# A change to a kernel

A Trainium2 kernel in Tile. Each change is traced through the code before it is run; then its result is given, and at the end why.

## The inputs

From the reference program:

~~~python
D_MODEL = 1024
BATCH = 1
SEQ = 512
DEPTH = 2
GRID_W = 64
CTX_LEN = 256
QBLOCK = 128
ROPE_THETA = 10000.0
NORM_EPS = 1e-6
NEG_INF = -1e30
DIFF_HEADS = 4
DIFF_QK_DIM = 32
DIFF_V_DIM = 64
SWA_Q_HEADS = 4
SWA_KV_HEADS = 2
SWA_HEAD_DIM = 64
WINDOW = 128
MLA_HEADS = 4
MLA_Q_RANK = 192
MLA_KV_RANK = 128
MLA_NOPE_DIM = 64
MLA_ROPE_DIM = 32
MLA_V_DIM = 64
GQA_Q_HEADS = 4
GQA_KV_HEADS = 2
GQA_HEAD_DIM = 64
FFN_DIM = 2816
CONV_WIDTH = 3
N_MOD = 6
DIFF_COLS = 4 * DIFF_HEADS * DIFF_QK_DIM + DIFF_HEADS * DIFF_V_DIM
SWA_COLS = (SWA_Q_HEADS + 2 * SWA_KV_HEADS) * SWA_HEAD_DIM
MLA_COLS = MLA_Q_RANK + MLA_KV_RANK + MLA_ROPE_DIM
GQA_COLS = (GQA_Q_HEADS + 2 * GQA_KV_HEADS) * GQA_HEAD_DIM
IN_COLS = DIFF_COLS + SWA_COLS + MLA_COLS + GQA_COLS
MIX_WIDTH = (DIFF_HEADS * DIFF_V_DIM + SWA_Q_HEADS * SWA_HEAD_DIM
             + MLA_HEADS * MLA_V_DIM + GQA_Q_HEADS * GQA_HEAD_DIM)
kernel_name = "hybrid_head_group_diffusion_trunk"
def setup_inputs(seed: int = 0) -> dict:
    key = jax.random.key(seed)
    keys = iter(jax.random.split(key, 32))
    L, D = DEPTH, D_MODEL
    def normal(shape, scale):
        return jax.random.normal(next(keys), shape, jnp.float32) * scale
    def gain(shape):
        return 1.0 + normal(shape, 0.05)
    return {
        "x": normal((BATCH, SEQ, D), 1.0),
        "c": normal((BATCH, D), 1.0),
        "ctx": normal((BATCH, CTX_LEN, D), 1.0),
        "c_ctx": normal((D,), 1.0),
        "w_mod": normal((L, D, N_MOD * D), 0.5 * D ** -0.5),
        "b_mod": normal((L, N_MOD * D), 0.01),
        "g_mix_pre": gain((L, D)),
        "g_mix_post": gain((L, D)),
        "g_ffn_pre": gain((L, D)),
        "g_ffn_post": gain((L, D)),
        "w_in": normal((L, D, IN_COLS), D ** -0.5),
        "diff_lam_q1": normal((L, DIFF_QK_DIM), 0.1),
        "diff_lam_k1": normal((L, DIFF_QK_DIM), 0.1),
        "diff_lam_q2": normal((L, DIFF_QK_DIM), 0.1),
        "diff_lam_k2": normal((L, DIFF_QK_DIM), 0.1),
        "diff_g_sub": gain((L, DIFF_V_DIM)),
        "swa_sink": normal((L, SWA_Q_HEADS), 1.0),
        "mla_g_q": gain((L, MLA_Q_RANK)),
        "mla_g_kv": gain((L, MLA_KV_RANK)),
        "mla_w_uq": normal((L, MLA_Q_RANK, MLA_HEADS * (MLA_NOPE_DIM + MLA_ROPE_DIM)), MLA_Q_RANK ** -0.5),
        "mla_w_ukv": normal((L, MLA_KV_RANK, MLA_HEADS * (MLA_NOPE_DIM + MLA_V_DIM)), MLA_KV_RANK ** -0.5),
        "gqa_g_q": gain((L, GQA_HEAD_DIM)),
        "gqa_g_k": gain((L, GQA_HEAD_DIM)),
        "w_out": normal((L, MIX_WIDTH, D), MIX_WIDTH ** -0.5),
        "ffn_w_up": normal((L, D, 2 * FFN_DIM), D ** -0.5),
        "ffn_conv_w": normal((L, CONV_WIDTH, 2 * FFN_DIM), CONV_WIDTH ** -0.5),
        "ffn_conv_b": normal((L, 2 * FFN_DIM), 0.01),
        "ffn_w_down": normal((L, FFN_DIM, D), FFN_DIM ** -0.5),
    }
def setup_inputs(seed=0):
    import zlib
    import numpy as np
    out = dict(_drawn_inputs(seed))
    spreads = {}
    factors = {'g_mix_pre': 2.896,
     'g_ffn_post': 2.824,
     'diff_lam_k1': 3.392,
     'diff_lam_q2': 6.309,
     'diff_lam_k2': 8.0,
     'diff_g_sub': 13.042,
     'swa_sink': 64.0,
     'mla_g_q': 8.0,
     'mla_g_kv': 6.954,
     'gqa_g_q': 8.0,
     'gqa_g_k': 8.0,
     'ffn_conv_b': 8.0}
    for name, (base, spread) in spreads.items():
        noise = np.random.default_rng([zlib.crc32(name.encode()), seed]).standard_normal(out[name].shape)
        drawn = base * np.exp(spread * noise) if base else spread * noise
        out[name] = jnp.asarray(drawn.astype(out[name].dtype))
    for name, factor in factors.items():
        out[name] = (out[name] * factor).astype(out[name].dtype)
    return out
~~~

## The kernel

This version passes the check below. Parts that the changes do not touch are left out, as marked.

~~~python
import math
from contextlib import ExitStack
import numpy as np
import concourse.bacc as bacc
import concourse.bass as bass
import concourse.tile as tile
from concourse import mybir
from concourse.bass_utils import run_bass_kernel_spmd
F32 = mybir.dt.float32
F32R = mybir.dt.float32r
AF = mybir.ActivationFunctionType
ALU = mybir.AluOpType
AX = mybir.AxisListType
PSUM = bass.MemoryType.PSUM
DRAM = bass.MemoryType.DRAM
P = 128
D = 1024
KD = D // P
S = 512
C = 256
T = S + C
GAP = 2
L = 2
FFN = 2816
NF = FFN // P
# ... lines 26 to 39 left out
def _in_cols():
# ... lines 41 to 57 left out
    vs = list(range(o1 + 384, o1 + 512)) + list(range(o3 + 384, o3 + 512))
# ... lines 59 to 73 left out
PC_LAYER = {}
# ... lines 75 to 80 left out
def _tables():
    pos = np.arange(S)
# ... lines 83 to 108 left out
def host_arrays(inp):
    f = {k: np.asarray(v) for k, v in inp.items()}
# ... lines 111 to 113 left out
    a["cv"] = np.broadcast_to(np.stack([f["c"][0], f["c_ctx"]])[None], (P, 2, D))
    tiles, (vd, vs) = _in_cols()
    wi = f["w_in"]
    a["win"] = np.stack([_ktiles(_take(wi, t)) for t in tiles], 1)
    a["winv"] = np.stack([_ktiles(_take(wi, t)) for t in (vd, vs)], 1)
    a["xn"] = np.concatenate([f["x"][0], f["ctx"][0]], 0).reshape(T // P, P, D)
    a["ct"] = np.stack([f["c"][0], f["c_ctx"]], 1).reshape(KD, P, 2).transpose(1, 0, 2)
    wm = f["w_mod"][0][:, :2 * D].reshape(KD, P, 2, 4, 256).transpose(3, 1, 0, 2, 4)
    a["wm0"] = wm[:, :, :, ::-1].reshape(4, P, KD, 512)
    wk = f["w_mod"][0].reshape(D, 6, D)[:, [2, 4, 3]].reshape(KD, P, 6, 512)
    a["wmk"] = wk.transpose(2, 1, 0, 3)
    a["wmod"] = f["w_mod"].reshape(L, D, 6, KD, P).transpose(0, 2, 3, 4, 1)
# ... lines 126 to 133 left out
    a["wout"] = f["w_out"].reshape(L, KD, P, D)
    a["wup"] = _ktiles(f["ffn_w_up"].reshape(L, D, 2 * NF, P).transpose(0, 2, 1, 3))
    a["wdn"] = f["ffn_w_down"].reshape(L, NF, P, D)
# ... lines 137 to 142 left out
    for l in range(L):
# ... lines 144 to 150 left out
        put("cb", l, _col(f["ffn_conv_b"][l]))
        put("gsub", l, f["diff_g_sub"][l][r % 64])
        put("gq", l, f["gqa_g_q"][l][d64])
        put("gk", l, f["gqa_g_k"][l][d64])
        mq = np.ones((P, 2), np.float32)
        mq[:, 0] = f["mla_g_q"][l][:128]
        mq[:64, 1] = f["mla_g_q"][l][128:]
        put("mq", l, mq)
        put("mkv", l, f["mla_g_kv"][l])
        put("sink", l, np.broadcast_to(f["swa_sink"][l][None], (P, 4)))
    a["pc"] = pc
    lam = np.stack([f["diff_lam_q1"], f["diff_lam_k1"], f["diff_lam_q2"], f["diff_lam_k2"]], 1)
    a["lam"] = np.broadcast_to(lam[None], (P,) + lam.shape)
    a["rope"], a["mask"], a["sel"] = _tables()
    a["ident"] = np.eye(P, dtype=np.float32)
    return {k: np.ascontiguousarray(v) for k, v in a.items()}
def _rot_cols_mla():
    out = []
    for half in range(2):
        for h in range(4):
            for ax in range(2):
                for i in range(8):
                    out.append(h * 96 + ax * 16 + half * 8 + i)
    return out
I32 = mybir.dt.int32
PB, PP = (5, 5), (3, 3)
ORDER = ("DQ0 DK0 Vd DQ1 late SK d0 ahead mask DK1 + SQ0 d1 GK Vs + d2 s0 + d3 GQ1 SQ1 + GQ0 s1 + s2 lam g0 + "
# ... lines 178 to 183 stand in the diff
        self.c = [pool.tile([P, KD, C + GAP], F32R, tag="hc", name="hc") for _ in range(2)]
    def seg(self, part, k, o, n):
        return self.x[part][:, k, o:o + n] if o < S else self.c[part][:, k, GAP + o - S:GAP + o - S + n]
    def gapped(self, part, k):
        return self.c[part][:, k]
class Prog:
    def __init__(self, tc, I, out, dump=None):
        self.tc, self.nc, self.I, self.out = tc, tc.nc, I, out
        self.dump = dump or {}
        self.ps = {}
    def pcc(self, l, name, j=0, n=1):
        o, _ = PC_LAYER[name]
        return self.pc[l][:, o + j:o + j + n]
    def split(self, src, hi, lo, eng):
        self.nc.scalar.activation(out=hi, in_=src, func=AF.Copy)
        n = src.shape[-1]
        step = 256 if eng is self.nc.gpsimd and len(src.shape) == 2 else n
        for o in range(0, n, step):
            c = slice(o, min(n, o + step)) if step < n else slice(None)
            a, b, d = (src[:, c], hi[:, c], lo[:, c]) if step < n else (src, hi, lo)
            eng.tensor_tensor(out=d, in0=a, in1=b.bitcast(F32), op=ALU.subtract)
    def weights(self, src, cols, pool=None, tags=("wh", "wl"), bufs=2, eng=None, raw="wr"):
        nc = self.nc
        raw = (self.wp if raw == "wr" else pool).tile([P, 1024], F32, tag=raw, bufs=3 if raw == "wr" else 2, name="wr")
        self.gate = nc.sync.dma_start(out=raw[:, :cols], in_=src)
        hi = (pool or self.wp).tile([P, 1024], F32R, tag=tags[0], bufs=bufs, name="wh")
        lo = (pool or self.wp).tile([P, 1024], F32R, tag=tags[1], bufs=bufs, name="wl")
        self.split(raw[:, :cols], hi[:, :cols], lo[:, :cols], eng or nc.gpsimd)
        return hi, lo
    def mm3(self, ps, lh, ll, rh, rl, first, last):
        mm = self.nc.tensor.matmul
        mm(ps, lh, rh, start=first, stop=False)
        mm(ps, lh, rl, start=False, stop=False)
        mm(ps, ll, rh, start=False, stop=last)
    def bank(self, tag):
        return self.ps[tag][0].tile([P, 512], F32, tag=tag, bufs=self.ps[tag][1], name=tag)
    def psum(self, st, name, **tags):
        p = st.enter_context(self.tc.tile_pool(name=name, bufs=1, space=PSUM, reuse_waits="tile"))
        self.ps.update({k: (p, v) for k, v in tags.items()})
    def wide(self, name, tag="A"):
        p, n = self.ps[tag]
        return p.tile([P, 1024], F32, tag=tag, bufs=n, name=name)
    def rsqrt(self, ss, n, inv):
        nc = self.nc
        v, y, w = (self.sp.tile([P, 12], F32, tag=t, bufs=2, name=t)[:, :n] for t in ("rs_v", "rs_y", "rs_w"))
        nc.vector.tensor_scalar(out=v, in0=ss, scalar1=inv, scalar2=EPS, op0=ALU.mult, op1=ALU.add)
        nc.vector.tensor_scalar(out=y.bitcast(I32), in0=v.bitcast(I32), scalar1=-0.5, scalar2=float(0x5F3759DF),
                                op0=ALU.mult, op1=ALU.add)
        nc.vector.tensor_scalar(out=v, in0=v, scalar1=-0.5, scalar2=None, op0=ALU.mult)
        for _ in range(3):
            if n == 1:
                nc.vector.scalar_tensor_tensor(out=w, in0=y, scalar=y, in1=v, op0=ALU.mult, op1=ALU.mult)
            else:
                nc.vector.tensor_tensor(out=w, in0=y, in1=y, op=ALU.mult)
                nc.vector.tensor_tensor(out=w, in0=w, in1=v, op=ALU.mult)
            nc.vector.scalar_tensor_tensor(out=y, in0=w, scalar=1.5, in1=y, op0=ALU.add, op1=ALU.mult)
        return y
    def bcast(self, cols, nt, tag):
        ps = self.bank(tag)
# ... lines 243 to 245 left out
    def run(self):
        tc, nc, I = self.tc, self.nc, self.I
        with ExitStack() as st:
            cp = st.enter_context(tc.tile_pool(name="const", bufs=1))
# ... lines 250 to 253 left out
            self.wp = st.enter_context(tc.tile_pool(name="wp", bufs=2))
            self.hp = st.enter_context(tc.tile_pool(name="hp", bufs=2))
            self.sp = st.enter_context(tc.tile_pool(name="small", bufs=2))
            self.dp = st.enter_context(tc.tile_pool(name="dram", bufs=1, space=DRAM))
            self.xs = self.dp.tile([T // P, P, D], F32, name="xs")
            self.ys = [self.dp.tile([KD, P, T], F32, name=f"ys{l}") for l in range(L)]
# ... lines 260 to 262 left out
    def layer(self, l, h):
        self.l, self.nb = l, PB[l]
        tc = self.tc
        tiles = [0, 1, 2, 3] if l == L - 1 else [4, 5, 0, 1, 2, 3]
        with ExitStack() as st:
            with tc.tile_pool(name=f"mixa{l}", bufs=1, reuse_waits="tile") as ma:
                with ExitStack() as s2:
                    self.psum(s2, f"psM{l}", A=2, pj=1, po=1, tp=2)
                    self.mq = s2.enter_context(tc.tile_pool(name=f"mixp{l}", bufs=1, reuse_waits="tile"))
                    if l == 0:
                        with tc.tile_pool(name="pre", bufs=1, reuse_waits="tile") as fp:
                            h = self.start(ma, fp)
                    self.mix(l, h, P * len(tiles), ma)
                self.psum(st, f"psD{l}", dn=2)
                with ExitStack() as s2:
                    self.psum(s2, f"psT{l}", tr=4)
                    h, up = self.wout(l, tiles, ma, s2.enter_context(tc.tile_pool(name=f"wo{l}", bufs=1, reuse_waits="tile")))
            with tc.tile_pool(name=f"ffn{l}", bufs=1, reuse_waits="tile") as fp:
                return self.ffn_main(l, tiles, fp, h, up)
    def start(self, ma, fp):
        nc, I, cp = self.nc, self.I, self.cp
# ... lines 284 to 312 left out
        def norm(o, n):
# ... lines 314 to 322 left out
            rs = self.rsqrt(ss[:, :n // P], n // P, 1.0 / D)
# ... lines 324 to 335 left out
        for c in range(4):
# ... lines 337 to 353 left out
            for k in (2 * c, 2 * c + 1):
                shift(k, 0, S)
            if c < 2:
                with self.tc.issue_after(self.gate.ins):
                    ws.append(self.weights(I["win"][0, (DQ0, DK0)[c]].rearrange("p k c -> p (k c)"), KD * P))
            if c == 1:
                norm(S, C)
        for k in range(KD):
            shift(k, S, C)
        self.early = ws
        return h
    def late(self):
        nc, I, cp = self.nc, self.I, self.cp
# ... lines 367 to 369 left out
        nc.sync.dma_start(out=self.sel, in_=I["sel"])
        self.lamv = cp.tile([P, L, 4, 32], F32, name="lamv")
        nc.sync.dma_start(out=self.lamv, in_=I["lam"])
        for l in range(1, L):
            nc.sync.dma_start(out=self.pc[l], in_=I["pc"][l])
        self.lam, self.gsub = [], []
        self.lams(0)
    def dump_hl(self, name, h, n):
        o = self.dump[name]
        for k in range(KD):
            for x in range(2):
                for a, b in ((0, S), (S, C)):
                    self.nc.gpsimd.dma_start(out=o[x * D + k * P:x * D + (k + 1) * P, a:a + b], in_=h.seg(x, k, a, b).bitcast(F32))
    def lams(self, l):
# ... lines 384 to 386 left out
        nc.vector.tensor_tensor(out=pr, in0=self.lamv[:, l, 0:4:2, :], in1=self.lamv[:, l, 1:4:2, :], op=ALU.mult)
        s = self.sp.tile([P, 2], F32, tag="ls", bufs=1, name="ls")
        nc.vector.tensor_reduce(out=s, in_=pr, axis=AX.X, op=ALU.add)
        nc.scalar.activation(out=s, in_=s, func=AF.Exp)
        lam = cp.tile([P, 1], F32, name=f"lam{l}")
        nc.vector.tensor_tensor(out=lam, in0=s[:, 0:1], in1=s[:, 1:2], op=ALU.subtract)
        nc.vector.tensor_scalar(out=lam, in0=lam, scalar1=li, scalar2=None, op0=ALU.add)
        self.lam.append(lam)
        g = cp.tile([P, 1], F32, name=f"gs{l}")
        nc.vector.tensor_scalar(out=g, in0=self.pcc(l, "gsub"), scalar1=1.0 - li, scalar2=None, op0=ALU.mult)
        self.gsub.append(g)
    def cond(self, fp):
        cb = [fp.tile([P, D], F32, name=f"cb{v}") for v in range(2)]
        for v in range(2):
            self.nc.sync.dma_start(out=cb[v], in_=self.I["cv"][:, v])
            self.nc.scalar.activation(out=cb[v], in_=cb[v], func=AF.Silu)
        return cb
    def mod_steps(self, fp, blocks, cb, bufs):
        nc = self.nc
        queue, todo = [], list(blocks)
        def load():
            if todo:
                raw = fp.tile([P, D], F32, tag="wm", bufs=bufs, name="wm")
                l, ch, f, _ = key = todo.pop(0)
                nc.sync.dma_start(out=raw, in_=self.I["wmod"][l, ch, f])
                queue.append((key, raw))
        def go():
            if not queue:
                return
            (l, ch, f, vs), raw = queue.pop(0)
            for v in vs:
                j = raw if v == vs[-1] else fp.tile([P, D], mybir.dt.bfloat16, tag="junk", bufs=1, name="junk")
                nc.vector.scalar_tensor_tensor(out=j, in0=raw, scalar=1.0, in1=cb[v], op0=ALU.mult, op1=ALU.mult,
                                               accum_out=self.mods[l][:, ch, f, v:v + 1])
            load()
            if f == KD - 1:
                m = self.mods[l][:, ch, :, 0:len(vs)]
                nc.vector.tensor_tensor(out=m, in0=m, in1=self.pcc(l, "bm", ch * KD, KD).unsqueeze(2).to_broadcast([P, KD, len(vs)]), op=ALU.add)
        for _ in range(bufs - 1):
            load()
        return go
    def mod_load(self, i, x):
        w = self.mq.tile([P, 4, 512], F32, tag="wk", bufs=2, name="wk")
        self.nc.sync.dma_start(out=w, in_=self.I["wmk"][i, :, 4 * x:4 * x + 4])
        return w
    def mod_rows(self, ps, w, x):
        for j in range(4):
            self.nc.tensor.matmul(ps[32 * j:32 * j + 32], self.ctz[:, 4 * x + j], w[:, j], start=x == 0, stop=x == 1, tile_position=(0, 32 * j))
    def mod_cols(self, ps, pool, tag):
        nc = self.nc
        row = pool.tile([P, 512], F32, tag="row", bufs=1, name="row")
        nc.scalar.activation(out=row, in_=ps, func=AF.Copy)
        mt = self.bank(tag)
        for j in range(4):
            nc.tensor.matmul(mt[:, 2 * j:2 * j + 2], row[:, j * P:(j + 1) * P], self.fold[:, 0:2], start=True, stop=True)
        return mt
    def mod_chunk(self, i, ws):
        ps = self.bank("tp")
        for x in range(2):
            self.mod_rows(ps, ws[x], x)
        mt = self.mod_cols(ps, self.mq, "tp")
        ch, f = (2, 4, 3)[i // 2], i % 2 * 4
# ... lines 449 to 455 stand in the diff
    def gates(self, l, kind, t, cg, pool, bufs):
        nc = self.nc
        v = t >= 4
        if v not in cg:
            c = self.sp.tile([P, KD], F32, tag="gate", bufs=2, name="gate")
            nc.vector.tensor_tensor(out=c, in0=self.mods[l][:, 2 if kind == "mix" else 5, :, int(v)],
                                    in1=self.pcc(l, "gmo" if kind == "mix" else "gfo", 0, KD), op=ALU.mult)
            dg = pool.tile([P, D], F32, tag="dgs", bufs=1, name="dgs").rearrange("p (k f) -> p k f", k=KD)
            nc.gpsimd.tensor_tensor(out=dg, in0=self.ident.unsqueeze(1).to_broadcast([P, KD, P]),
                                    in1=c.unsqueeze(2).to_broadcast([P, KD, P]), op=ALU.mult)
            cg[v] = pool.tile([P, D], F32, tag="cg", bufs=bufs, name="cg")
            for i in range(2):
                ps = self.bank("tr")
                nc.tensor.matmul(ps, self.onesp, dg[:, 4 * i:4 * i + 4].rearrange("p k f -> p (k f)"), start=True, stop=True)
                nc.scalar.activation(out=cg[v][:, i * 512:(i + 1) * 512], in_=ps, func=AF.Copy)
        return cg[v]
    def coefs(self, l, kind, tiles):
        c0, out = (0 if kind == "mix" else 3), {}
        for v in ((1, 0) if tiles[0] >= 4 else (0,)):
            sc = self.sp.tile([P, KD], F32, tag="coef", bufs=2, name="coef")
            self.nc.vector.scalar_tensor_tensor(out=sc, in0=self.mods[l][:, c0 + 1, :, v], scalar=1.0,
                                                in1=self.pcc(l, "gmp" if kind == "mix" else "gfp", 0, KD), op0=ALU.add, op1=ALU.mult)
            out[v] = (sc, self.mods[l][:, c0, :, v])
        return out
    def post_norm(self, y, cg, xsrc, dst, pool, eng):
        nc = self.nc
# ... lines 482 to 493 stand in the diff
        sc, sh = coef
        o = t * P if t < 4 else GAP + (t - 4) * P
        hi, lo = (a[:, :, o:o + P] for a in (h.x if t < 4 else h.c))
        for i in (0, 4):
            ps = self.bank("tr")
            m = pool.tile([P, 4, P], F32, tag="m", bufs=2, name="m")
            for k in range(4):
                nc.tensor.transpose(ps[:, k * P:(k + 1) * P], x[:, (i + k) * P:(i + k + 1) * P], self.ident)
            for k in range(4):
                src, a, b = ps[:, k * P:(k + 1) * P], sc[:, i + k:i + k + 1], sh[:, i + k:i + k + 1]
                if i:
                    nc.vector.tensor_scalar(out=m[:, k], in0=src, scalar1=a, scalar2=b, op0=ALU.mult, op1=ALU.add)
                else:
                    nc.scalar.activation(out=m[:, k], in_=src, func=AF.Identity, bias=b, scale=a)
            self.split(m, hi[:, i:i + 4], lo[:, i:i + 4], nc.vector if i else nc.gpsimd)
    def proj(self, l, m, h, n, mp, early=False, scale=1.0, sq=None):
        nc = self.nc
        hi, lo = self.early.pop(0) if early and self.early else self.weights(self.I["win"][l, m].rearrange("p k c -> p (k c)"), KD * P)
        wide = self.wide("pw") if early else None
        p = self.mq.tile([P, T], F32, tag="p", bufs=PP[self.l], name="p")
        for o, w in (((S, C), (0, S)) if l else ((0, S), (S, C))):
            if o >= n:
                continue
            ps = (self.bank("tp") if o else wide[:, :w]) if early else self.bank("pj")
            for k in range(KD):
                self.mm3(ps[:, :w], hi[:, k * P:(k + 1) * P], lo[:, k * P:(k + 1) * P],
                         h.seg(0, k, o, w), h.seg(1, k, o, w), k == 0, k == KD - 1)
            nc.scalar.activation(out=p[:, o:o + w], in_=ps[:, :w], func=AF.Copy if isinstance(scale, float) else AF.Identity, scale=scale)
# ... lines 522 to 524 left out
    def rope(self, p, tab, mp, rows=None):
        nc = self.nc
        ct, st = (self.ropet[:, 0], self.ropet[:, 1]) if tab == 64 else (self.ropet[:, 2], self.ropet[:, 3])
        u = self.mq.tile([P, T], F32, tag="u", bufs=1, name="u")[:, :S]
        if rows is None:
            nc.vector.tensor_tensor(out=u[0:64], in0=p[64:128, :S], in1=st[64:128], op=ALU.mult)
            nc.vector.tensor_tensor(out=u[64:128], in0=p[0:64, :S], in1=st[0:64], op=ALU.mult)
            a, b = 0, 128
        else:
            nc.vector.tensor_tensor(out=u[64:96], in0=p[96:128, :S], in1=st[96:128], op=ALU.mult)
            nc.vector.scalar_tensor_tensor(out=u[96:128], in0=p[64:96, :S], scalar=-1.0, in1=st[64:96], op0=ALU.mult, op1=ALU.mult)
            a, b = 64, 128
        nc.gpsimd.tensor_tensor(out=p[a:b, :S], in0=p[a:b, :S], in1=ct[a:b], op=ALU.mult)
        nc.vector.tensor_tensor(out=p[a:b, :S], in0=p[a:b, :S], in1=u[a:b], op=ALU.add)
    def hilo(self, p, n, mp, a=0, b=P):
        f = self.mq.tile([P, 2, T], F32R, tag="f", bufs=2, name="f")
        self.split(p[a:b, :n], f[a:b, 0, :n], f[a:b, 1, :n], self.nc.gpsimd)
        return f
    def scratch(self):
        return self.dp.tile([2, P, T], F32, tag="sc", bufs=16, name="sc")
    def op(self, mp):
        return mp.tile([P, 2, T], F32R, tag="op", bufs=4, name="op")
    def headnorm(self, p, n, g, selcol, mp, pattern, tag, ut):
        nc = self.nc
        nt = n // P
        sq = self.mb.tile([P, T], F32, tag=ut, bufs=self.nb, name="sq")
# ... lines 551 to 554 left out
        rs = self.rsqrt(ss[:, :2 * nt], 2 * nt, 1.0 / 64)
        self.spread(p, n, rs, g, pattern, mp, tag, ut)
    def spread(self, p, n, rs, g, pattern, mp, tag, ut):
        nc = self.nc
        nt = n // P
        le = (self.mq if ut == "u" else self.mb).tile([P, T], F32, tag=ut, bufs=1 if ut == "u" else self.nb, name="le")
        if pattern == 32:
            nc.gpsimd.tensor_copy(le[:, :n].rearrange("p (t x h j) -> p t x h j", x=2, h=2, j=32),
                                  rs.rearrange("p (t h) -> p t h", h=2).unsqueeze(2).unsqueeze(4).to_broadcast([P, nt, 2, 2, 32]))
        else:
            nc.gpsimd.tensor_copy(le[:, :n].rearrange("p (t j) -> p t j", j=64), rs.unsqueeze(2).to_broadcast([P, 2 * nt, 64]))
        for o, w in ((0, S), (S, C)):
            if o < n:
                rb = self.bcast(lambda t: le[:, o + t * P:o + (t + 1) * P], w // P, tag)
                nc.vector.scalar_tensor_tensor(out=p[:, o:o + w], in0=p[:, o:o + w], scalar=g, in1=rb[:, :w], op0=ALU.mult, op1=ALU.mult)
    def fullnorm(self, p, n, rs, g):
        for o, w in ((0, S), (S, C)):
            if o < n:
                rb = self.bcast(lambda t: rs[:, o // P + t:o // P + t + 1].to_broadcast([P, P]), w // P, "pj")
                self.nc.vector.scalar_tensor_tensor(out=p[:, o:o + w], in0=p[:, o:o + w], scalar=g, in1=rb[:, :w], op0=ALU.mult, op1=ALU.mult)
    def vweights(self, l, j):
        return [self.weights(self.I["winv"][l, j][:, 4 * i:4 * i + 4].rearrange("p k c -> p (k c)"), 1024,
                             eng=None if l or j else self.nc.vector) for i in range(2)]
    def vpair(self, ps, t0, ws, h):
        mm = self.nc.tensor.matmul
        for t in (t0, t0 + 1):
# ... lines 581 to 598 left out
    def vsplit(self, vt, t, ps):
        src = ps.rearrange("p (t d) -> p t d", d=64)
# ... lines 601 to 616 left out
    def rot(self, l, m, h, n, mp):
# ... lines 618 to 626 left out
        elif m == GK:
            p = self.proj(l, m, h, n, mp, sq=sq)
            rs = self.sums([(sq, P)], n, self.sel[:, 0:2], 64)
# ... lines 630 to 662 left out
        self.gate = self.nc.sync.dma_start(out=o[64:96, :, :n].bitcast(F32), in_=rs[:, a:a + 32, :n].rearrange("h r n -> r h n"))
        return o
    def softmax(self, mp, passes, qcol, keys, fac, sink=None, mask=None):
# ... lines 666 to 683 left out
        ps = full[:, base:base + nk]
        st = self.sp.tile([P, 4], F32, tag="st", bufs=8, name="st")
        mx, nm, rs, es = (st[:, i:i + 1] for i in range(4))
        if fac is None:
# ... lines 688 to 690 left out
            scale = 1.0
        else:
            scale, ns = fac
            nc.vector.tensor_reduce(out=mx, in_=ps[:, :nk], axis=AX.X, op=ALU.max)
            nc.vector.tensor_tensor(out=nm, in0=mx, in1=ns, op=ALU.mult)
        pt = self.mb.tile([P, T], F32, tag="P", bufs=self.nb, name="P")
# ... lines 697 to 732 left out
    def values(self, c, kts, pos, ptile, vt, vh, yrow, y):
# ... lines 734 to 737 left out
        for i in range(0, len(kts), 2):
            pair = kts[i:i + 2]
# ... lines 740 to 752 left out
        tmp = self.mb.tile([P, 256], F32, tag="to", bufs=1, name="to")[yrow:yrow + 64]
        dst = y[yrow:yrow + 64, c * 256:(c + 1) * 256]
# ... lines 755 to 763 left out
    def mix(self, l, h, TQ, mp):
        tc, nc, I = self.tc, self.nc, self.I
        with ExitStack() as st:
            self.mb = st.enter_context(tc.tile_pool(name=f"mixb{l}", bufs=1, reuse_waits="tile"))
# ... lines 768 to 773 left out
    def streams(self, l, h, TQ, mp, nsink):
# ... lines 775 to 789 left out
        ops = {}
        held = []
        def diff(hd):
# ... lines 793 to 797 left out
            def fin(yt=y["d"]):
# ... lines 799 to 817 left out
            return self.mb.tile([P, T], F32, tag="P", bufs=self.nb, name="yr")
# ... lines 819 to 841 left out
        def mask():
            raw = self.mq.tile([P, T], F32, tag="p", bufs=PP[self.l], name="mraw")
# ... lines 844 to 868 left out
        for _ in range(4):
# ... lines 870 to 879 left out
    def mla(self, l, h, TQ, mp, res):
        nc, I = self.nc, self.I
# ... lines 882 to 889 left out
        tmp = [self.hp.tile([P, KD * S], F32R, tag="hx", name="mt") for _ in range(2)]
# ... lines 891 to 911 left out
        for pr in range(2):
            m = slice(pr * P, (pr + 1) * P)
            res["k"].append(self.parts(lambda ps, o, w: self.mm3(ps[:, :w], wkh[:, m], wkl[:, m], kvh[:, o:o + w], kvl[:, o:o + w], True, True), T, mp))
        yield
        wqh, wql = self.weights(I["wuq"][l].rearrange("p k c -> p (k c)"), 768)
        def up(ps, o, w, m):
            for k in range(2):
                c = slice(k * 384 + m * P, k * 384 + (m + 1) * P)
                r = P if k == 0 else 64
                self.mm3(ps[:, :w], wqh[:r, c], wql[:r, c], cq[k][0][:r, o:o + w], cq[k][1][:r, o:o + w], k == 0, k == 1)
        qr = self.mq.tile([P, T], F32, tag="p", bufs=PP[self.l], name="qr")
        for o, w in ((0, S), (S, C)):
            if o < TQ:
                ps = self.bank("pj")
                up(ps, o, w, 2)
                nc.scalar.activation(out=qr[:, o:o + w], in_=ps[:, :w], func=AF.Copy)
        self.rope(qr, 32, mp)
        res["qr"] = self.rot_scratch(self.hilo(qr, TQ, mp), TQ, 0, 64, 64)
        res["q"] = [self.parts(lambda ps, o, w: up(ps, o, w, pr), TQ, mp) for pr in range(2)]
        yield
    def parts(self, make, n, mp):
        nc = self.nc
        f = self.mq.tile([P, 2, T], F32R, tag="f", bufs=2, name="f")
        for o, w in ((0, S), (S, C)):
            if o < n:
                ps = self.bank("pj")
                make(ps, o, w)
                self.split(ps[:, :w], f[:, 0, o:o + w], f[:, 1, o:o + w], nc.vector)
# ... lines 940 to 942 left out
    def token_mm(self, ps, ah, al, bh, bl, first, last):
        mm = self.nc.tensor.matmul
        for i, (a, b) in enumerate(((ah, bh), (ah, bl), (al, bh))):
            for c in (slice(0, 512), slice(512, 1024)):
                mm(ps[:, c], a, b[:, c], start=first and i == 0, stop=last and i == 2)
    order = (0, 1, 2, 3, 6, 7, 4, 5)
    def out_operands(self, l, mp, TQ, tag, stage):
# ... lines 950 to 952 left out
        for i in range(0, t.shape[1] // T, 2):
            k = self.order[len(self.yh)]
            self.yh[k] = hi, lo = [t[:, (i + x) * T:(i + x + 1) * T] for x in range(2)]
            raw = stage()
            self.nc.sync.dma_start(out=raw[:, :TQ], in_=self.ys[l][k][:, :TQ])
            self.split(raw[:, :TQ], hi[:, :TQ], lo[:, :TQ], self.nc.vector)
    def wout(self, l, tiles, ma, wop):
        nc, I = self.nc, self.I
        TQ = P * len(tiles)
        ws = dict(zip(self.order, self.wo))
        for j, k in enumerate(self.order[2:]):
            ws[k] = self.weights(I["wout"][l, k], D, wop, ("woh", "wol"), 6, nc.vector if j % 2 else None, "wr" if j < 2 else "xr")
        self.out_operands(l, ma, TQ, "v", lambda: wop.tile([P, D], F32, tag="x1", bufs=2, name="yr"))
        yh = self.yh
        h = Hidden(self.hp)
        if tiles[0] >= 4:
            for a in h.c:
                nc.gpsimd.memset(a[:, :, 0:GAP].bitcast(F32), 0.0)
        cg = {}
        coef = self.coefs(l, "ffn", tiles)
        pend = []
        pss = {}
        for i, t in enumerate(tiles):
            c = slice(t * P, (t + 1) * P)
            ts = tiles[:2] if i == 0 else tiles[i:i + 1] if i > 1 else ()
            for a in ts:
                pss[a] = self.wide("wo", "dn")
            for k, a in [(k, a) for k in self.order[:5] for a in ts] + [(k, a) for a in ts for k in self.order[5:]]:
                b = slice(a * P, (a + 1) * P)
                self.token_mm(pss[a], yh[k][0][:, b], yh[k][1][:, b], *ws[k], k == self.order[0], k == self.order[-1])
            ps = pss[t]
            x = wop.tile([P, D], F32, tag="x1", bufs=2, name="x1")
            g = self.gates(l, "mix", t, cg, wop, 1)
            rest = [f() for f in pend]
            self.post_norm(ps, g, (self.xs if l else I["xn"])[t], x, wop, nc.vector)
            nc.sync.dma_start(out=self.xs[t], in_=x)
            if f"xm{l}" in self.dump:
                nc.gpsimd.dma_start(out=self.dump[f"xm{l}"][c], in_=x)
            if t == tiles[-1]:
                s1, s2 = ((0, 2 * P), (2 * P, P)) if l == L - 1 else ((S, C), (0, 3 * P))
                up = [(m, self.wide("ue", "dn"), self.weights(I["wup"][l, m].rearrange("p k c -> p (k c)"), KD * P)) for m in (0, NF)]
                self.up_part(*up[0], h, s1)
            for f in rest:
                f()
            pend = [lambda x=x, t=t: self.pre_norm(x, t, coef[t >= 4], h, wop)]
        self.up_part(*up[0], h, s2)
        self.up_part(*up[1], h, s1)
        pend[0]()()
        self.up_part(*up[1], h, s2)
        return h, up
    def up_part(self, m, ps, w, h, *segs):
        hi, lo = w
        for o, n in segs:
# ... lines 1006 to 1026 stand in the diff
                        _, ps, w = early[0]
                        self.up_part(*early.pop(0), h, (3 * P, P))
                    else:
# ... lines 1030 to 1090 stand in the diff
        if not last:
            self.earlyv = self.vweights(l + 1, 0), {}
            raw = self.wp.tile([P, 1024], F32, tag="wr", bufs=3, name="vr")
            for i, t in enumerate((4, 0)):
                ps = self.wide("ve", "dn")[:, :512]
                self.vpair(ps, t, self.earlyv[0], hn)
                r = self.earlyv[1][t] = raw[:, i * 512:(i + 1) * 512]
                nc.scalar.activation(out=r, in_=ps, func=AF.Copy)
                if i == 0:
                    pend[0]()()
        su.close()
        return None if last else hn
def kernel(**inputs):
    arrays = host_arrays(inputs)
    nc = bacc.Bacc("TRN2", target_bir_lowering=False, num_devices=1, dynamic_dma_scratch_size=1024)
    I = {k: nc.dram_tensor(k, a.shape, mybir.dt.from_np(a.dtype), kind="ExternalInput").ap() for k, a in arrays.items()}
    out = nc.dram_tensor("out", [S // P, P, D], F32, kind="ExternalOutput").ap()
    with tile.TileContext(nc, schedule_with_timeline_sim=True) as tc:
        Prog(tc, I, out).run()
    r = run_bass_kernel_spmd(nc, [arrays], core_ids=[0])
    o = np.asarray(r.results[0]["out"])
    return o.reshape(1, S, D)
~~~

## The check

Each version is built for the chip and then run in the instruction-level simulator with its race detector on. The run must end, and the outputs must be finite and agree with the reference within bounds. A version can fail by a data race, a semaphore race, a deadlock, NaN or inf, wrong values, a read of memory that it has not written, or a refusal by the build. The simulator fills memory that was never written with NaN and refuses most reads of bytes that still belong to an earlier tile. Tile gives a tile its slot at its first write; tiles of one tag take their slots in the order in which the code first writes them, while other ready work may be reordered; a deadlock over slots is found when the kernel is built.

## Change 1, to the kernel above

~~~diff
--- before.py
+++ after.py
@@ -178,6 +178,8 @@
          "mla g1 s3 g2 g3 mla mla l0 l1 l2 out l3",
          "DQ0 Vd DK0 DK1 GQ0 mask Vs DQ1 SQ1 d0 SK d1 d2 GK GQ1 SQ0 d3 s0 s1 s2 mla mla g0 g1 g2 s3 mla out g3 "
          "l0 l1 l2 l3")
+def like(a, b):
+    return a.rearrange("p (a d) -> p a d", a=2) if len(b.shape) == 3 else a
 class Hidden:
     def __init__(self, pool):
         self.x = [pool.tile([P, KD, S], F32R, tag="hx", name="hx") for _ in range(2)]
@@ -449,7 +451,7 @@
         self.nc.vector.tensor_tensor(out=self.mods[0][:, ch, f:f + 4], in0=mt[:, :8].rearrange("p (f v) -> p f v", v=2),
                                      in1=self.pcc(0, "bm", ch * KD + f, 4).unsqueeze(2).to_broadcast([P, 4, 2]), op=ALU.add)
     def rms(self, src, pool):
-        junk = pool.tile([P, D], mybir.dt.bfloat16, tag="sj", bufs=1, name="sj")
+        junk = like(pool.tile([P, D], mybir.dt.bfloat16, tag="sj", bufs=1, name="sj"), src)
         ss = self.sp.tile([P, 1], F32, tag="ss", bufs=4, name="ss")
         self.nc.scalar.activation(out=junk, in_=src, func=AF.Square, accum_out=ss)
         return self.rsqrt(ss, 1, 1.0 / D)
@@ -482,12 +484,12 @@
         x = pool.tile([P, D], F32, tag="xr", bufs=2, name="xr")
         nc.sync.dma_start(out=x, in_=xsrc)
         rs = self.rms(y, pool)
-        nc.vector.scalar_tensor_tensor(out=dst, in0=y, scalar=rs, in1=cg, op0=ALU.mult, op1=ALU.mult)
-        eng.tensor_tensor(out=dst, in0=dst, in1=x, op=ALU.add)
+        nc.vector.scalar_tensor_tensor(out=dst, in0=y, scalar=rs, in1=like(cg, y), op0=ALU.mult, op1=ALU.mult)
+        eng.tensor_tensor(out=dst, in0=dst, in1=like(x, dst), op=ALU.add)
     def pre_norm(self, x, t, coef, h, pool):
         rs = self.rms(x, pool)
         xn = pool.tile([P, D], F32, tag="dgs", bufs=1, name="xn")
-        self.nc.scalar.activation(out=xn, in_=x, func=AF.Copy, scale=rs)
+        self.nc.scalar.activation(out=like(xn, x), in_=x, func=AF.Copy, scale=rs)
         return lambda: self.by_feature(xn, t, coef, h, pool)
     def by_feature(self, x, t, coef, h, pool):
         nc = self.nc
@@ -1006,21 +1008,83 @@
             for k in range(KD):
                 hh, hl = (h.gapped(x, k) if o == S else h.seg(x, k, o, n) for x in range(2))
                 self.mm3(ps[:, o:o + hh.shape[1]], hi[:, k * P:(k + 1) * P], lo[:, k * P:(k + 1) * P], hh, hl, k == 0, k == KD - 1)
+    PLACE = dict(zip((1, 3, 4, 7, 2, 5, 6), range(7)))
+    def operand(self, j, pair, tmp, fp, ntp):
+        nc = self.nc
+        (g1, g2), (w1, w2) = pair
+        a11, a21, a12, a22 = (g.rearrange("p (t h c) -> p t h c", h=2, c=P)[:, :, x] for g in (g1, g2) for x in range(2))
+        b11, b12, b21, b22 = (w[:, 512 * x:512 * x + 512] for w in (w1, w2) for x in range(2))
+        if j in (5, 7):
+            tmp["s"] = fp.tile([P, ntp, P], F32, tag="S", bufs=2, name="S")
+            tmp["t"] = fp.tile([P, 512], F32, tag="T", bufs=2, name="T")
+        s, t = tmp.get("s"), tmp.get("t")
+        def s_(x, y, op):
+            nc.vector.tensor_tensor(out=s, in0=x, in1=y, op=op)
+        def t_(x, y):
+            nc.gpsimd.tensor_tensor(out=t, in0=x, in1=y, op=ALU.subtract)
+        if j == 5:
+            s_(a21, a22, ALU.add)
+            t_(b12, b11)
+        elif j == 6:
+            s_(s, a11, ALU.subtract)
+            t_(b22, t)
+        elif j == 3:
+            s_(a12, s, ALU.subtract)
+        elif j == 4:
+            t_(t, b21)
+        elif j == 7:
+            s_(a11, a21, ALU.subtract)
+            t_(b22, b12)
+        x = {1: a11, 2: a12, 4: a22}.get(j, s)
+        w = {1: b11, 2: b21, 3: b22}.get(j, t)
+        ah, al = (fp.tile([P, ntp, P], F32R, tag=n, bufs=4, name=n) for n in ("ah", "al"))
+        bh, bl = (fp.tile([P, 512], F32R, tag=n, bufs=4, name=n) for n in ("bh", "bl"))
+        self.split(x, ah, al, nc.vector)
+        self.split(w, bh, bl, nc.gpsimd)
+        return ah, al, bh, bl
+    def product(self, j, pairs, tmps, fp, ntp, acc, first):
+        nc = self.nc
+        ops = [self.operand(j, p, t, fp, ntp) for p, t in zip(pairs, tmps)]
+        for t0 in range(0, ntp, 2):
+            n = min(2, ntp - t0)
+            ps = self.wide("dn", "dn")
+            for x in range(n):
+                t = t0 + x
+                for i, (ah, al, bh, bl) in enumerate(ops):
+                    self.mm3(ps[:, 512 * x:512 * x + 512], ah[:, t], al[:, t], bh, bl, i == 0, i == len(ops) - 1)
+            y = acc[:, self.PLACE[j], 512 * t0:512 * (t0 + n)]
+            if first:
+                nc.scalar.activation(out=y, in_=ps[:, :512 * n], func=AF.Copy)
+            else:
+                nc.vector.tensor_tensor(out=y, in0=y, in1=ps[:, :512 * n], op=ALU.add)
+    def inner(self, l, i, fp):
+        raw = fp.tile([P, 1024], F32, tag="dr", bufs=4, name="dr")
+        self.gate = self.nc.sync.dma_start(out=raw, in_=self.I["wdn"][l, i])
+        return raw
+    def combine(self, acc):
+        v = {j: acc[:, p] for j, p in self.PLACE.items()}
+        for out, x, y, op in ((6, 6, 1, ALU.add), (1, 1, 2, ALU.add), (7, 7, 6, ALU.add), (3, 3, 6, ALU.add), (3, 3, 5, ALU.add),
+                              (4, 7, 4, ALU.subtract), (7, 7, 5, ALU.add)):
+            self.nc.vector.tensor_tensor(out=v[out], in0=v[x], in1=v[y], op=op)
     def ffn_main(self, l, tiles, fp, h, early):
         nc, I = self.nc, self.I
         last = l == L - 1
         W = S if last else T + GAP
-        acc = {t: fp.tile([P, D], F32, tag="x", bufs=6, name="acc") for t in tiles}
-        sizes = [3, 3, 4, 4, 4, 4]
+        N = S if last else T
+        ntp = N // 256
+        acc = fp.tile([P, 7, ntp * 512], F32, name="acc")
+        sizes = [4, 4, 4, 4, 4, 2]
         i = 0
         todo = None
         pend = []
+        work = []
         su = ExitStack()
         self.psum(su, f"psA{l}", A=2)
         up = su.enter_context(self.tc.tile_pool(name=f"up{l}", bufs=1, reuse_waits="tile"))
         for gi, sz in enumerate(sizes):
             gt, dw = [], []
-            for i in range(i, i + sz):
+            fin = gi == len(sizes) - 1
+            for n, i in enumerate(range(i, i + sz)):
                 uv = []
                 for m in (i, NF + i):
                     if early:
@@ -1030,61 +1094,75 @@
                         ps = self.wide("up")
                         w = self.weights(I["wup"][l, m].rearrange("p k c -> p (k c)"), KD * P)
                         self.up_part(m, ps, w, h, *(((0, S),) if last else ((S, C), (0, S))))
-                    u = up.tile([P, T + GAP], F32, tag="ut", bufs=4, name="ut")
+                    u = up.tile([P, T + GAP], F32, tag="ut", bufs=4 if last else 3, name="ut")
                     nc.scalar.activation(out=u[:, :W], in_=ps[:, :W], func=AF.Identity, bias=self.pcc(l, "cb", m), scale=self.pcc(l, "w1", m))
                     nc.vector.scalar_tensor_tensor(out=u[:, 1:W], in0=ps[:, 0:W - 1], scalar=self.pcc(l, "w0", m), in1=u[:, 1:W],
                                                    op0=ALU.mult, op1=ALU.add)
                     nc.vector.scalar_tensor_tensor(out=u[:, 0:W - 1], in0=ps[:, 1:W], scalar=self.pcc(l, "w2", m), in1=u[:, 0:W - 1],
                                                    op0=ALU.mult, op1=ALU.add)
                     uv.append(u)
+                    for _ in range((4, 3)[len(uv) - 1] if fin else (2, 1)[len(uv) - 1]):
+                        if work:
+                            work.pop(0)()
                 a, v = uv
                 nc.scalar.activation(out=a[:, :W], in_=a[:, :W], func=AF.Silu)
-                nc.vector.tensor_tensor(out=a[:, :W], in0=a[:, :W], in1=v[:, :W], op=ALU.mult)
-                gh = fp.tile([P, T + GAP], F32R, tag="gh", bufs=5, name="gh")
-                gl = fp.tile([P, T + GAP], F32R, tag="gl", bufs=5, name="gl")
-                self.split(a[:, :W], gh[:, :W], gl[:, :W], nc.gpsimd)
-                gt.append((gh, gl))
-                dw.append(self.weights(I["wdn"][l, i], 1024, fp, ("dh", "dl"), 4))
+                g = fp.tile([P, N], F32, tag="gr", bufs=6, name="gr")
+                nc.vector.tensor_tensor(out=g[:, :S], in0=a[:, :S], in1=v[:, :S], op=ALU.mult)
+                if not last:
+                    nc.vector.tensor_tensor(out=g[:, S:], in0=a[:, S + GAP:W], in1=v[:, S + GAP:W], op=ALU.mult)
+                if fin:
+                    raw = self.inner(l, i, fp)
+                    gh, gl = (fp.tile([P, N], F32R, tag="gr", bufs=6, name="gp") for _ in range(2))
+                    self.split(g, gh, gl, nc.gpsimd)
+                    halves = []
+                    for x in range(2):
+                        bh, bl = (fp.tile([P, 512], F32R, tag=y, bufs=4, name=y) for y in ("bh", "bl"))
+                        self.split(raw[:, 512 * x:512 * x + 512], bh, bl, nc.gpsimd)
+                        halves.append((bh, bl))
+                    gt.append((gh, gl))
+                    dw.append(halves)
+                else:
+                    gt.append(g)
+                    while not work and len(dw) < len(gt):
+                        dw.append(self.inner(l, i - n + len(dw), fp))
                 if l == 0:
                     with self.tc.issue_after(self.gate.ins):
                         if todo is None:
                             cb = self.cond(up)
                             order = [(0, 5, (0, 1)), (1, 1, (0, 1)), (1, 0, (0, 1))] + [(1, ch, (0,)) for ch in (2, 3, 4, 5)]
-                            todo = self.mod_steps(up, [(y, ch, f, vs) for y, ch, vs in order for f in range(KD)], cb, 6)
+                            todo = self.mod_steps(up, [(y, ch, f, vs) for y, ch, vs in order for f in range(KD)], cb, 2)
                         for _ in range(3):
                             todo()
             i += 1
-            fin = gi == len(sizes) - 1
-            if fin:
-                su.close()
-                self.psum(su, f"psU{l}", tr=4)
-                up = su.enter_context(self.tc.tile_pool(name=f"fin{l}", bufs=1, reuse_waits="tile"))
-                cg = {}
-                for t in tiles:
-                    self.gates(l, "ffn", t, cg, up, 2)
-                if not last:
-                    hn = Hidden(self.hp)
-                    coef = self.coefs(l + 1, "mix", tiles)
+            if not fin:
+                pairs = [((gt[x], gt[x + 1]), (dw[x], dw[x + 1])) for x in range(0, sz, 2)]
+                tmps = [{} for _ in pairs]
+                work = [lambda j=j, p=pairs, t=tmps, f=gi == 0: self.product(j, p, t, fp, ntp, acc, f) for j in (1, 2, 5, 6, 3, 4, 7)]
+                continue
+            self.combine(acc)
+            su.close()
+            self.psum(su, f"psU{l}", tr=4)
+            up = su.enter_context(self.tc.tile_pool(name=f"fin{l}", bufs=1, reuse_waits="tile"))
+            cg = {}
+            for t in tiles:
+                self.gates(l, "ffn", t, cg, up, 2)
+            if not last:
+                hn = Hidden(self.hp)
+                coef = self.coefs(l + 1, "mix", tiles)
             for t in tiles:
                 ps = self.wide("dn", "dn")
-                o = t * P + (GAP if t >= 4 else 0)
-                for k in range(sz):
-                    self.token_mm(ps, gt[k][0][:, o:o + P], gt[k][1][:, o:o + P], *dw[k], k == 0, k == sz - 1)
-                y = acc[t]
-                if gi == 0:
-                    nc.scalar.activation(out=y, in_=ps, func=AF.Copy)
-                else:
-                    nc.vector.tensor_tensor(out=y, in0=y, in1=ps, op=ALU.add)
-                if not fin:
-                    continue
+                o = t * P
+                for x in range(2):
+                    for k in range(sz):
+                        self.mm3(ps[:, 512 * x:512 * x + 512], gt[k][0][:, o:o + P], gt[k][1][:, o:o + P], *dw[k][x], k == 0, k == sz - 1)
+                y = acc[:, t % 2 * 2:t % 2 * 2 + 2, t // 2 * 512:t // 2 * 512 + 512]
+                nc.vector.tensor_tensor(out=y, in0=y, in1=like(ps, y), op=ALU.add)
                 self.post_norm(y, cg[t >= 4], self.xs[t], y, up, nc.vector if t == tiles[-1] else nc.gpsimd)
-                if f"xf{l}" in self.dump:
-                    nc.gpsimd.dma_start(out=self.dump[f"xf{l}"][t * P:(t + 1) * P], in_=y)
                 if last:
-                    nc.sync.dma_start(out=self.out[t], in_=y)
+                    nc.sync.dma_start(out=like(self.out[t], y), in_=y)
                     continue
                 if t < 4:
-                    nc.sync.dma_start(out=self.xs[t], in_=y)
+                    nc.sync.dma_start(out=like(self.xs[t], y), in_=y)
                 for f in pend:
                     f()()
                 pend = [lambda y=y, t=t: self.pre_norm(y, t, coef[t >= 4], hn, up)]
~~~

### Trace

1. Hunks in order.
- `like` gives a 3-D view `p (a d) -> p a d` when the other operand has three dims.
- `rms`, `post_norm`, `pre_norm` use it on `sj`, `cg`, `xr`, `xn`.
- `operand`, `product`, `inner`, `combine` are new: tags `S`, `T` (2 buffers), `ah`, `al`, `bh`, `bl`, `dr` (4), PSUM tag `dn`, DRAM `wdn`.
- `ffn_main`: `acc` becomes one tile `[P, 7, ntp*512]`; sizes become 4,4,4,4,4,2; `ut` has 3 buffers in layer 0; `gr` has 6; `wm` drops to 2; `work` is a queue of seven products.
- The tail combines, adds the last two inner blocks directly, then normalises and stores 3-D slices.

2. Algebra. With g1, g2 viewed as `(t h c)`, the generator yields a11 = g1 h0, a21 = g1 h1, a12 = g2 h0, a22 = g2 h1, matching the names on the left. For weights it yields b11, b12 from w1 and b21, b22 from w2. In run order 1,2,5,6,3,4,7:
- P1 = a11·b11, P2 = a12·b21.
- j=5: s = a21+a22, t = b12−b11. j=6: s = s−a11, t = b22−t.
- j=3: s = a12−s, against b22. j=4: a22 against t−b21. j=7: fresh s = a11−a21, t = b22−b12.

`combine` then gives 6=P6+P1, 1=P1+P2, 7=P7+U2, 3=P3+U2+P5, 4=U3−P4, 7=U3+P5. Expanding C21 = U3−P4 with P4 = a22(T2−b21) leaves a21·b11+a22·b21. These are the Winograd outputs.

3. Are places right? `PLACE` is 1→0, 3→1, 4→2, 7→3, 2→4, 5→5, 6→6. For t=4 the slice is places 0:2 (C11, C12), columns 1024:1536. For t=5 it is 2:4 (C21, C22), the same columns. `product` writes pair t0 at `512*t0`; with ntp=3 the trips are t0=0 (n=2) and t0=2 (n=1, columns 1024:1536). All 7×1536 columns are first written by the ACT copy for gi=0 (`f=gi==0` bound by default), so later adds read written data.

4. Token columns. `g[:, :S]` takes `a[:, :S]` and `g[:, S:]` takes `a[:, 514:770]`, 256 columns. The tail uses `o = t * P` into N columns, so dropping GAP there is correct.

5. The work queue and `dr`. For gi=1: n=0 pops 2+1, n=1 pops 2+1, n=2 pops the seventh after its first u. `while not work and len(dw) < len(gt)` then loads indices start+0..2 at n=2 and start+3 at n=3. The four old raws had their last reader, product 7, earlier in code. In the last group n=0 pops 4+3=7, so nothing is left for `combine` to miss. Blocks: 20 through products plus 2 direct make 22.

6. Could `gr` deadlock with 6 slots? Four old g plus n=0 and n=1 make six. The seventh allocation, at n=2, follows product 7, which releases the old ones. Last group: old four released at n=0, then g0, gh0, gl0, g1, gh1, gl1; six fit even with g0 live. No tile waits on a later reader.

7. `S`/`T`: two pairs take both slots at j=5. At j=7 the new tiles wait for the splits of j=3 and j=4, which come earlier. `ah`/`al`: two per product, four slots. `bh`/`bl`: the last group holds four, allocated after all seven products. In-place `s_(s, a11, …)` after product 5's split is a write after read on tracked tiles, and Tile orders it.

8. `wm` with 2 buffers: one load up front, then each `go` pops one and loads one into the other slot. 22×3=66 calls cover 7×8=56 blocks, so every `mods` column that those blocks hold, (0,5) included, is written before `gates`. `ut` with 3: two live, one ahead.

9. PSUM. `dn` is 2×2 banks and `A` 2×2 banks, eight in all; after `su.close()`, `tr=4` takes A's place. Each 512-column half is its own bank, with `start` at i==0 or k==0. The Trainium skill's PSUM page says `first_mm` clears the `has_written` bits of the whole 2 KiB bank on the quadrants it writes, so two groups that both use it must not be open at once in the same bank × quadrant; halves here do not share one. Early `ue` tiles are consumed in gi=0, before any product.

10. Operands. `split(x, ah, al, nc.vector)` takes a 3-D source in one piece; weights go in 256-column pieces to GpSimd, all SBUF. The final add has one PSUM input, `like(ps, y)`. F32R tiles are written as F32R by ACT and the subtract. `accum_out=ss` now sums a `[P,2,512]` view into one column; the ScalarE tables page describes the accumulator as a sum along the free dim, which a 3-D view also is. That a builder check treats it otherwise is not shown. DMA to `like(self.xs[t], y)` keeps partitions in dim 0.

11. Space in layer 0, bytes per partition. fp: acc 43008, S 3072, T 4096, ah+al 12288, bh+bl 16384, dr 16384, gr 18432; sum 113664. up: ut 3×3104=9312, cb 8192, wm 8192, junk 2048; sum 27744. Together 141408. Before: x 24576, gh+gl 10×3104=31040, dh+dl 32768, ut 12416, cb 8192, wm 24576, junk 2048; sum 135616. Growth is 5792. With wp 28672 and hp 32768+16512 the new visible total is 219360. Trn2 has 229376 per partition; `dynamic_dma_scratch_size=1024`, read as 1024 per partition, leaves 228352, so 8992 for the const and small pools.

12. What must fit in 8992? Two `pc` of about 1064, `mods` 768, `ident` and `onesp` 1024, `lamv` 1024, `ctz` 1024, plus small tiles and other constants: roughly 8 KB. `ropet` as four float32 rows of 512 would add 8192 if it sits in const. Its allocation, and those of several constants, are in lines left out, so the total cannot be formed. Without `ropet` in const it fits, and the fourth `ut` buffer (3104) would probably not, which agrees with the reduction to 3. This remains the main open risk.

13. Tail races. y slices of different t are disjoint; `pend` reads y after the post-norm that writes it, tracked through `acc`. `hn` takes the `hx` slots after the last `up_part` on h.

14. Precision: P6 and P7 involve sums of two or three terms, each split hi/lo in three passes, so the extra rounding is a small multiple of float32 level.

15. Weighing. No ordering, slot, index or algebra fault was found. The riskiest new access is the reuse of `gr` and `dr` across groups, closed by the seventh pop at n=2 before `while not work`. The forecast is a pass, with a build refusal for space as the main alternative.

Verdict before the run: it passes the check (chance of passing: 69 in 100).

### Result

The version passed the check.

## Why change 1 passed

A near version deadlocked:

~~~text
DeadlockException: Deadlock detected!
Tile coef_15395 (needed by I-15396, InstTensorScalarPtr from kernel.py::478) is waiting for a slot of tag 'coef' (without tag= or offset=, a tile's tag is its name) of pool 'small' (bufs=2); all of that tag's slots are held by coef_10889, coef_10891.
Tile dp_10794 (needed by I-10796, InstTensorTensor from kernel.py::206) is waiting for a slot of tag 'dr' of pool 'ffn0' (bufs=4); all of that tag's slots are held by dp_10522, dp_10523, dp_10793, dr_10785.
[cut]
~~~

From that version to this one (the hunks that bear on the fault; 3 others are left out):

~~~diff
--- before.py
+++ after.py
@@ -1098,5 +1102,5 @@
                                                    op0=ALU.mult, op1=ALU.add)
                     uv.append(u)
-                    for _ in range((2, 1)[len(uv) - 1] if n < 2 or not fin else 7):
+                    for _ in range((4, 3)[len(uv) - 1] if fin else (2, 1)[len(uv) - 1]):
                         if work:
                             work.pop(0)()
@@ -1107,16 +1111,19 @@
                 if not last:
                     nc.vector.tensor_tensor(out=g[:, S:], in0=a[:, S + GAP:W], in1=v[:, S + GAP:W], op=ALU.mult)
-                raw = fp.tile([P, 1024], F32, tag="dr", bufs=4, name="dr")
-                self.gate = nc.sync.dma_start(out=raw, in_=I["wdn"][l, i])
                 if fin:
+                    raw = self.inner(l, i, fp)
                     gh, gl = (fp.tile([P, N], F32R, tag="gr", bufs=6, name="gp") for _ in range(2))
                     self.split(g, gh, gl, nc.gpsimd)
-                    dh, dl = (fp.tile([P, 1024], F32R, tag="dr", bufs=4, name="dp") for _ in range(2))
-                    self.split(raw, dh, dl, nc.gpsimd)
+                    halves = []
+                    for x in range(2):
+                        bh, bl = (fp.tile([P, 512], F32R, tag=y, bufs=4, name=y) for y in ("bh", "bl"))
+                        self.split(raw[:, 512 * x:512 * x + 512], bh, bl, nc.gpsimd)
+                        halves.append((bh, bl))
                     gt.append((gh, gl))
-                    dw.append((dh, dl))
+                    dw.append(halves)
                 else:
                     gt.append(g)
-                    dw.append(raw)
+                    while not work and len(dw) < len(gt):
+                        dw.append(self.inner(l, i - n + len(dw), fp))
                 if l == 0:
                     with self.tc.issue_after(self.gate.ins):
~~~

The tightest place is the last group, where both blocks' split operands must be live at once, together with block 1's raw weights until they are split. The blocks' raws take two of the four `dr` slots. The halves go to `tag=y, bufs=4` with `y` in `("bh", "bl")`: two blocks times two halves is four of each, exactly the slots. They are held until the tail matmuls. The pops `(4, 3)` run all seven products in block 0, before any half is written, so no product waits behind a held half.

The near version put the split operands on `dr` too: one raw and two `dp` per block. Block 0's raw is freed by its split, which leaves five tiles for four slots. Its message lists the holders: `dp_10522` and `dp_10523` (by their numbers and the code's order block 0's pair), `dr_10785` and `dp_10793` (block 1's raw and high half). `dp_10794`, the low half, waits. Its write, I-10796, also reads the raw, so the raw cannot be freed first; block 0's pair is read for every token tile, and in the tail printed above the later tiles need `dn` slots held by sums that also take block 1. That closes the cycle. The `coef` line is likely downstream: its holders probably await the layer 0 tail.

The deciding rule is in the message: a tile waits while all slots of its tag are held.

The trace in hindsight. Step 7 decided it: "The last group holds four, allocated after all seven products", with step 5's count of 4+3=7 pops at n=0. Those are the very lines that differ from the near version, though the trace did not name the overload of `dr`, five live tiles for four slots, that they avoid. Recounted: 113664, 27744, 141408, 135616, 5792 and 219360 all hold. Step 12 rested on left-out allocations and a guess at the constants; the pass settles that the space suffices, not whether a fourth `ut` buffer would fit (not run). Step 10's doubt about `accum_out` over a 3-D view is settled for this build and simulator, not for a chip.

To carry over. When split operands that live until a final matmul share a tag with their raw source, count both halves of every live block, plus the raw still being split, against `bufs`, and check that earlier queued users of the tag are written before the held tiles.
